# A change to a kernel

A Trainium2 kernel in Tile for eight cores. Each change is traced through the code before it is run; then its result is given, and at the end why.

## The inputs

From the reference program:

~~~python
D_MODEL = 2048
BATCH = 1
SEQ = 512
DEPTH = 1
FOX_HEAD_DIM = 128
FOX_WIDTH = D_MODEL // 2
FOX_HEADS = FOX_WIDTH // FOX_HEAD_DIM
RWKV_HEAD_DIM = 64
RWKV_WIDTH = D_MODEL // 2
RWKV_HEADS = RWKV_WIDTH // RWKV_HEAD_DIM
DECAY_LORA = max(32, int(round(D_MODEL ** 0.5 * 1.8 / 32)) * 32)
AAA_LORA = max(32, int(round(D_MODEL ** 0.5 * 1.8 / 32)) * 32)
Q_BLOCK = 128
RMS_EPS = 1e-6
GN_EPS = 64e-5
L2_EPS = 1e-12
FOX_SIZES = (FOX_WIDTH, FOX_WIDTH, FOX_WIDTH, FOX_WIDTH, FOX_HEADS)
RWKV_SIZES = (RWKV_WIDTH, RWKV_WIDTH, RWKV_WIDTH, RWKV_WIDTH, DECAY_LORA, AAA_LORA)
FOX_COLS = sum(FOX_SIZES)
RWKV_COLS = sum(RWKV_SIZES)
IN_COLS = FOX_COLS + RWKV_COLS + 2 * D_MODEL
kernel_name = "fox_rwkv7_gated_parallel_hybrid"
_drawn_inputs = setup_float32
def setup_float32(seed: int = 0) -> dict:
    key = jax.random.key(0)
    ks = jax.random.split(key, 20)
    n = jax.random.normal
    L, D = DEPTH, D_MODEL
    return {
        "x": n(ks[0], (BATCH, SEQ, D), jnp.float32),
        "norm_gain": 1.0 + 0.05 * n(ks[1], (L, D), jnp.float32),
        "w_in": n(ks[2], (L, D, IN_COLS), jnp.float32) * D ** -0.5,
        "fox_forget_bias": 3.0 + 0.5 * n(ks[3], (L, FOX_HEADS), jnp.float32),
        "rwkv_shift_mix": jax.random.uniform(ks[4], (L, RWKV_COLS), jnp.float32),
        "rwkv_w0": jax.random.uniform(ks[5], (L, RWKV_WIDTH), jnp.float32, -6.5, -1.5),
        "rwkv_w2": n(ks[6], (L, DECAY_LORA, RWKV_WIDTH), jnp.float32) * 0.5 * DECAY_LORA ** -0.5,
        "rwkv_a0": 0.1 * n(ks[7], (L, RWKV_WIDTH), jnp.float32),
        "rwkv_a2": n(ks[8], (L, AAA_LORA, RWKV_WIDTH), jnp.float32) * AAA_LORA ** -0.5,
        "rwkv_k_k": 0.85 + 0.05 * n(ks[9], (L, RWKV_WIDTH), jnp.float32),
        "rwkv_k_a": 1.0 + 0.05 * n(ks[10], (L, RWKV_WIDTH), jnp.float32),
        "rwkv_r_k": -0.04 + 0.02 * n(ks[11], (L, RWKV_HEADS, RWKV_HEAD_DIM), jnp.float32),
        "rwkv_ln_w": 1.0 + 0.05 * n(ks[12], (L, RWKV_WIDTH), jnp.float32),
        "rwkv_ln_b": 0.02 * n(ks[13], (L, RWKV_WIDTH), jnp.float32),
        "w_proj_fox": n(ks[14], (L, FOX_WIDTH, D), jnp.float32) * FOX_WIDTH ** -0.5,
        "w_proj_rwkv": n(ks[15], (L, RWKV_WIDTH, D), jnp.float32) * RWKV_WIDTH ** -0.5,
        "w_out": n(ks[16], (L, D, D), jnp.float32) * D ** -0.5,
        "final_norm_gain": 1.0 + 0.05 * n(ks[17], (D,), jnp.float32),
    }
def setup_float32(seed=0):
    import zlib
    import numpy as np
    out = dict(_drawn_inputs(seed))
    spreads = {}
    factors = {'rwkv_w2': 8.0,
     'rwkv_a0': 6.271,
     'rwkv_k_k': 4.531,
     'rwkv_k_a': 4.337,
     'rwkv_r_k': 4.888,
     'rwkv_ln_w': 4.73,
     'rwkv_ln_b': 8.0}
    for name, (base, spread) in spreads.items():
        noise = np.random.default_rng([zlib.crc32(name.encode()), seed]).standard_normal(out[name].shape)
        drawn = base * np.exp(spread * noise) if base else spread * noise
        out[name] = __import__('jax').numpy.asarray(drawn.astype(out[name].dtype))
    for name, factor in factors.items():
        out[name] = (out[name] * factor).astype(out[name].dtype)
    return out
def setup_inputs():
    return {k: jnp.asarray(v).astype(jnp.bfloat16) for k, v in setup_float32(0).items()}
~~~

## The kernel

This version passes the check below. Parts that the changes do not touch are left out, as marked.

~~~python
import math
from concourse import mybir
import concourse.bass as bass
BF = mybir.dt.bfloat16
F32 = mybir.dt.float32
ACT = mybir.ActivationFunctionType
ALU = mybir.AluOpType
AX = mybir.AxisListType
C8 = ("core_a", "core_b", "hbm")
GROUPS = [list(range(8))]
P = 128
T = 512
D = 2048
FOXW = 1024
RB = 4104
# ... lines 16 to 22 stand in the diff
        "fox_forget_bias": v,
        "rwkv_w0": v, "rwkv_a0": v, "rwkv_k_k": v, "rwkv_k_a": v,
        "rwkv_ln_w": v, "rwkv_ln_b": v,
        "rwkv_r_k": (None, C8, None),
        "rwkv_w2": (None, None, C8), "rwkv_a2": (None, None, C8),
        "w_proj_fox": (None, None, C8), "w_proj_rwkv": (None, None, C8),
        "w_out": (None, None, C8),
        "final_norm_gain": (C8,),
    }
def kernel(tc, ins, outs):
    nc = tc.nc
    V = nc.vector
    x = ins["x"][0]
    win = ins["w_in"][0]
    out = outs[0][0]
    spid = nc.sync.partition_id()
    with tc.sbuf_pool(name="const", bufs=1) as cp, tc.sbuf_pool(name="act", bufs=1) as ap, tc.sbuf_pool(name="tmp", bufs=2) as tp, \
            tc.psum_pool(name="pu", bufs=2) as pu, tc.psum_pool(name="pw", bufs=4) as pw, \
            tc.psum_pool(name="ph", bufs=1) as ph:
        def at(shape, dt, name):
            return ap.tile(list(shape), dt, name=name, tag=SHARE.get(name, name))
        def psu(shape=(P, 512), dt=F32):
            return pu.tile(list(shape), dt, name="u", tag="u")
        def psw(shape=(P, 512), dt=F32):
# ... lines 47 to 64 stand in the diff
        def send(dst, src, pat="R p f -> S p R f"):
            i = nsem[0]
            nsem[0] += 1
            inc = cc.remote_dma_broadcast_einops(dst, src, remote_sem=cc.sems[i], repeat=pat)
            cc.wait_inc(cc.sems[i], inc, acquire=[dst])
        chain = []
        def queued(inst, lag=2):
            if len(chain) >= lag:
                tc.add_manual_dep(inst.ins, chain[-lag].ins.name, dep, reason="bounded load queue")
            chain.append(inst)
        def wcols(t, col, n, dyn=None, pieces=1):
            for j in range(pieces):
                kk = 16 // pieces
                rows = win[j * kk * P:(j + 1) * kk * P]
                src = rows[:, bass.ds(spid * (n if dyn is None else dyn) + col, n)]
                with nc.allow_non_contiguous_dma(reason="narrow column slices"):
                    queued(nc.sync.dma_start(out=t[:, j * kk:(j + 1) * kk, :], in_=src.rearrange("(k p) c -> p k c", p=P)))
        w_fvf = at([P, 16, 154], BF, "w_fvf")
        wkr = at([P, 2, 16, P], BF, "w_kr")
        wvz = at([P, 2, 16, P], BF, "w_vz")
        w_k, w_r, w_v, w_zb = wkr[:, 0], wkr[:, 1], wvz[:, 0], wvz[:, 1]
        w_fq = at([P, 16, P], BF, "w_fq")
        w_fk = at([P, 16, P], BF, "w_fk")
        w_fz = at([P, 16, P], BF, "w_fz")
        w_ga = at([P, 16, 256], BF, "w_ga")
        w_gb = at([P, 16, 256], BF, "w_gb")
        wcols(w_fvf[:, :, 0:P], 2048, P)
        wcols(w_fvf[:, :, P:P + 1], 4096, 1)
# ... lines 93 to 134 stand in the diff
        xn = at([P, 1024], BF, "xn")
        ss = tp.tile([P, 1], F32, name="ss")
        nc.scalar.activation(xn[:], xh[:], ACT.Square, accum_out=ss[:])
        pss0 = psw((P, 1))
        nc.tensor.matmul(pss0[:], lhsT=pairm[:], rhs=ss[:], start=True, stop=True)
        ms = tp.tile([P, 1], F32, name="ms")
        nc.vector.tensor_scalar(out=ms[:], in0=pss0[:], scalar1=1.0 / D, scalar2=1e-6, op0=ALU.mult, op1=ALU.add)
        rs = tp.tile([P, 1], F32, name="rs")
        nc.gpsimd.tensor_tensor(out=rs[:], in0=ms[:], in1=mhalf[:, 0:1], op=ALU.pow)
        nc.vector.tensor_scalar(out=xn[:], in0=xh[:], scalar1=rs[:], scalar2=None, op0=ALU.mult)
        hs = at([P, 4, 2, 2, 64], BF, "hs")
        for g in range(4):
# ... lines 147 to 149 left out
            for j in range(2):
# ... lines 151 to 155 left out
                else:
                    for hf in range(2):
                        nc.scalar.activation(hs[:, g, j, hf], pt[:, j, 64 * hf:64 * hf + 64], ACT.Copy,
                                             scale=gc[:, kb + 8 * hf:kb + 8 * hf + 1])
# ... lines 160 to 165 left out
        nc.vector.tensor_copy(wkr[0:1, 1, 0, 0:1], hT[0:1, 0, 0, 0, 0:1])
        wcols(w_r, RB, P, pieces=2)
        wcols(w_v, RB + 2048, P, pieces=2)
        wcols(w_zb, RB + 3072, P, pieces=2)
        wcols(w_fq, 0, P, pieces=2)
        wcols(w_fk, 1024, P, pieces=2)
        wcols(w_fz, 3072, P, pieces=2)
        wcols(w_ga, GA, 256, pieces=2)
        wcols(w_gb, GB, 256, pieces=2)
        w_pfr = at([P, 2, 8, 256], BF, "w_pfr")
        w_pf, w_pr = w_pfr[:, 0], w_pfr[:, 1]
        queued(nc.sync.dma_start(out=w_pf, in_=ins["w_proj_fox"][0].rearrange("(k p) c -> p k c", p=P)))
# ... lines 178 to 244 stand in the diff
        nc.vector.tensor_scalar(out=kah[:, 0:1], in0=pc[:, 19:20], scalar1=0.5, scalar2=None, op0=ALU.mult)
        nc.vector.tensor_scalar(out=kah[:, 1:2], in0=pc[:, 19:20], scalar1=-0.5, scalar2=1.0, op0=ALU.mult, op1=ALU.add)
# ... lines 247 to 265 stand in the diff
                                           in1=t1[0:m, 0:512], op0=ALU.mult, op1=ALU.add)
            return o
        def bt(name, dt=BF, shape=(P, T)):
            return at(shape, dt, name)
        vx = bt("vx", shape=(P, 4, P))
        fl = bt("fl", F32, shape=(P, 4))
        lo = bt("lo", shape=(P, 4, 24))
        for t in range(4):
            ps = psw((P, 154))
            for i, q in enumerate(KORD):
                nc.tensor.matmul(ps[:, 0:153], lhsT=hrhs(q)[:, t * P:(t + 1) * P], rhs=w_fvf[:, kidx(q), 0:153],
                                 start=(i == 0), stop=False)
            nc.tensor.matmul(ps[:, 128:129], lhsT=ones_r[:], rhs=fb[:], start=False, stop=True)
# ... lines 279 to 292 stand in the diff
        nc.tensor.matmul(psd, lhsT=w2[:], rhs=thw[0:96, :], start=True, stop=True)
        sg = bt("sg", F32)
        nc.scalar.activation(sg[:], psd, ACT.Tanh, bias=w0h[:, 0:1], scale=0.5)
        ld = bt("ld", F32)
        V.tensor_scalar(out=ld, in0=sg[:], scalar1=-CDEC / 2, scalar2=-CDEC / 2, op0=ALU.mult, op1=ALU.add)
        cum = bt("cum", F32)
        V.tensor_tensor_scan(cum[:], rst[:].rearrange("p a b -> p (a b)"), ld, 0.0, ALU.mult, ALU.add)
        nc.scalar.activation(E[:, :, 1:65], cum[:].rearrange("p (a b) -> p a b", b=64), ACT.Exp)
        Em = bt("Em")
        nc.scalar.activation(Em[:], cum[:], ACT.Exp, scale=-1.0)
        ks = shifted(proj(w_k), 1, "k")
        kkr = bt("kkr")
        V.tensor_scalar(out=kkr[:], in0=ks[:], scalar1=pc[:, 18:19], scalar2=None, op0=ALU.mult)
        sq = bt("sq")
        nc.scalar.activation(sq[:], kkr[:], ACT.Square)
        pss = psw((P, 4, 2))
        for p in range(4):
            nc.tensor.matmul(pss[:, p, :], lhsT=sq[:, p * P:(p + 1) * P], rhs=bd[:, 0:P:64], start=True, stop=True)
        ssm = bt("ssm", F32, shape=(P, 4, 2))
        V.tensor_scalar(out=ssm[:], in0=pss[:], scalar1=1e-24, scalar2=None, op0=ALU.max)
        rnf = bt("rnf", F32, shape=(P, 4, 2))
        nc.gpsimd.tensor_tensor(out=rnf[:].rearrange("p a b -> p (a b)"), in0=ssm[:].rearrange("p a b -> p (a b)"),
                                in1=mhalf[:], op=ALU.pow)
        rnh = bt("rnh", BF, shape=(P, 4, 2, 64))
        V.tensor_copy(rnh[:], rnf[:].unsqueeze(3).to_broadcast([P, 4, 2, 64]))
        rn = psw((P, 4, P))
        for p in range(4):
# ... lines 320 to 326 stand in the diff
        nc.scalar.activation(tha[:], psa[:], ACT.Tanh, bias=w0h[:, 1:2], scale=0.5)
        av = bt("av")
        V.tensor_scalar(out=av[:], in0=tha[:], scalar1=0.5, scalar2=0.5, op0=ALU.mult, op1=ALU.add)
# ... lines 330 to 336 stand in the diff
            return t[:].rearrange("p (a b) -> p a b", b=64)
        WC = E[:, :, 64:65].to_broadcast([P, 8, 64])
        kt = bt("kt")
        V.tensor_tensor(out=c8(kt), in0=c8(kk), in1=E[:, :, 0:64], op=ALU.mult)
# ... lines 341 to 351 stand in the diff
        def gram(l, r, h):
            ps = psw((P, 4, P))
            for p in range(4):
                nc.tensor.matmul(ps[:, p, :], lhsT=l[64 * h:64 * h + 64, p * P:(p + 1) * P],
                                 rhs=r[64 * h:64 * h + 64, p * P:(p + 1) * P], start=True, stop=True)
            return ps
        def mb(m):
            return m.unsqueeze(1).to_broadcast([P, 4, P])
        idb = mb(ident[:])
        LT, Dm, DT = [], [], []
        GB1 = at([P, 4, 4, P], BF, "GB1")
        GB2 = at([P, 4, 4, P], BF, "GB2")
        for h in range(2):
# ... lines 365 to 375 left out
            V.tensor_tensor(out=dt_, in0=dt_, in1=idb, op=ALU.add)
            DT.append(dt_)
        for s in LEV:
            nb = 64 // s
            def half(t, j, p=None):
                if p is None:
                    return t.rearrange("q (n two s) -> q n two s", two=2, s=s)[:, :, j, :]
                return t[:, p * P:(p + 1) * P].rearrange("q (n two s) -> q n two s", two=2, s=s)[:, :, j, :]
            for h in range(2):
                fD = Dm[h].rearrange("q a b -> q (a b)")
                fDT = DT[h].rearrange("q a b -> q (a b)")
                X = xz[s, h]
# ... lines 388 to 395 stand in the diff
                        nc.tensor.matmul(ps[:, p], lhsT=DT[h][:, p, :], rhs=half(X[:], 0, p), start=True, stop=False)
                        nc.tensor.matmul(ps[:, p], lhsT=ident[:], rhs=half(fD, 0, p), start=False, stop=True)
                    nc.scalar.activation(half(fD, 0), ps[:].rearrange("q a n s -> q (a n) s"), ACT.Copy)
                ps = psw((P, 4, nb, s))
                for p in range(4):
                    nc.tensor.matmul(ps[:, p], lhsT=X[:, p * P:(p + 1) * P], rhs=half(fDT, 1, p), start=True, stop=False)
                    nc.tensor.matmul(ps[:, p], lhsT=ident[:], rhs=half(fDT, 1, p), start=False, stop=True)
                nc.scalar.activation(half(fDT, 1), ps[:].rearrange("q a n s -> q (a n) s"), ACT.Copy)
        vr = shifted(proj(w_v), 2, "v")
        KX = bt("KX", shape=(P, 4, 2, P))
        Vt = bt("Vt", shape=(P, 4, P))
        bht = bt("bht", shape=(P, 4, P))
        kht = bt("kht", shape=(P, 4, P))
        def ttr(src):
            ps = psw((P, 4, P), BF)
            for p in range(4):
                nc.tensor.transpose(ps[:, p, :], src[:, p * P:(p + 1) * P], ident[:])
            return ps
        ps = ttr(kt)
        nc.scalar.activation(KX[:, :, :, 0:64], ps[:].rearrange("q a (h k) -> q a h k", h=2), ACT.Copy)
        ps = ttr(bh)
        nc.scalar.activation(bht[:], ps[:], ACT.Copy)
        ps = ttr(kh)
        nc.scalar.activation(kht[:], ps[:], ACT.Copy)
        ps = ttr(vr)
        V.tensor_copy(Vt[:], ps[:])
        BmT, AbT, AkT = [], [], []
        for h in range(2):
# ... lines 424 to 430 stand in the diff
            for h in range(2):
                nc.tensor.matmul(ps[:, p, h, :], lhsT=BmT[h][:, p, :], rhs=Vt[:, p, 64 * h:64 * h + 64], start=True, stop=True)
        nc.scalar.activation(KX[:, :, :, 64:128], ps[:], ACT.Copy)
        nPQ = bt("nPQ", shape=(P, 4, 2, P))
        for h in range(2):
            ps = psw((P, 4, P))
            for p in range(4):
                nc.tensor.matmul(ps[:, p, :], lhsT=DT[h][:, p, :], rhs=KX[:, p, h, :], start=True, stop=True)
            if h == 0:
                nc.scalar.activation(nPQ[:, :, h, :], ps[:], ACT.Copy, scale=-1.0)
# ... lines 441 to 447 stand in the diff
            for h in range(2):
                po = slice(64 * h, 64 * h + 64)
                for p in range(4):
                    nc.tensor.matmul(hg[e][po, p * 64:(p + 1) * 64], lhsT=nPQ[rw, p, h, 0:64], rhs=bht[rw, p, po],
                                     start=(p == 0), stop=False, skip_group_check=True)
                for p in range(4):
                    o = hg[e][po, 256 + p * 64:256 + (p + 1) * 64]
                    nc.tensor.matmul(o, lhsT=kht[rw, p, po], rhs=Vt[rw, p, po], start=False, stop=False, skip_group_check=True)
                    nc.tensor.matmul(o, lhsT=bht[rw, p, po], rhs=nPQ[rw, p, h, 64:128], start=False, stop=(p == 3),
                                     skip_group_check=True)
            g4 = gtbd.rearrange("q (a two) k -> q a two k", two=2)[:, :, e, :]
            d4 = dW[:].rearrange("q (a two) k -> q a two k", two=2)[:, :, e, :]
            for h in range(2):
                po = slice(64 * h, 64 * h + 64)
                V.tensor_tensor(out=g4[po, :, po], in0=hg[e][po, 0:256].rearrange("q (a k) -> q a k", k=64),
                                in1=d4[po], op=ALU.add)
        ps = psw((P, 4, P))
        for h in range(2):
            for p in range(4):
                nc.tensor.matmul(ps[64 * h:64 * h + 64, p, :], lhsT=nPQ[:, p, h, 0:64], rhs=AbT[h][:, p, :],
# ... lines 468 to 473 stand in the diff
            for p in range(4):
                nc.tensor.matmul(Y[h][po, p * P:(p + 1) * P], lhsT=Vt[:, p, po], rhs=AkT[h][:, p, :],
# ... lines 476 to 481 stand in the diff
            o = hg[e][:, 256 + p * 64:256 + (p + 1) * 64]
            if c > 0:
                for h in range(2):
                    po = slice(64 * h, 64 * h + 64)
                    nc.tensor.matmul(Y[h][po, c * 64:(c + 1) * 64], lhsT=S[po, c, :], rhs=RhT[po, c * 64:(c + 1) * 64],
                                     start=False, stop=(c == 7), skip_group_check=True)
                if c < 7:
# ... lines 489 to 553 stand in the diff
        kT = bt("kT")
        ps = proj(w_fk)
        nc.scalar.activation(kT[:], ps[:], ACT.Copy)
        ps = proj(w_fz)
        fth = bt("fth")
        nc.scalar.activation(fth[:], ps[:], ACT.Tanh, scale=0.5)
        fzs = bt("fzs")
        V.scalar_tensor_tensor(out=fzs[:], in0=fth[:], scalar=1.0, in1=ps[:], op0=ALU.add, op1=ALU.mult)
        PT = [bt(f"PT{k}", shape=(P, 4 - k, P)) for k in range(4)]
        for i in range(4):
            n = (i + 1) * P
            ps = psw()
            nc.tensor.matmul(ps[:, 0:n], lhsT=qT[:, i * P:n], rhs=kT[:, 0:n], start=True, stop=False, skip_group_check=True)
            nc.tensor.matmul(ps[:, i * P:n], lhsT=ident[:], rhs=cneg[:], start=False, stop=True, skip_group_check=True)
            lg = tp.tile([P, T], F32, name="lg")
            V.tensor_add(lg[:, 0:n], ps[:, 0:n], cbn[:, 0:n])
            nm = tp.tile([P, 1], F32, name="nm")
            V.tensor_reduce(out=nm[:], in_=lg[:, 0:n], axis=AX.X, op=ALU.max, negate=True)
            pr = tp.tile([P, T], BF, name="pr")
            sm = tp.tile([P, 1], F32, name="sm")
# ... lines 574 to 580 stand in the diff
            for k in range(i + 1):
                nc.any.tensor_copy(PT[k][:, i - k, :], pst[:, k, :])
        po_ = psw()
        for k in range(4):
            nc.tensor.matmul(po_[:, k * P:T], lhsT=vx[:, k, :], rhs=PT[k][:], start=(k == 0), stop=(k == 3),
# ... lines 586 to 626 stand in the diff
            sq1 = tp.tile([P, 1], F32, name="sq1")
            nc.scalar.activation(jk[:], tt[:], ACT.Square, accum_out=sq1[:])
            V.tensor_mul(snd[:, 0:256], tt[:], fgb[:])
            V.tensor_copy(snd[:, 256:257], sq1[:])
            V.tensor_sub(snd[:, 257:258], sq1[:], snd[:, 256:257])
            rcv = rcvs[t]
            send(rcv, snd[:])
            s2 = tp.tile([P, 1], F32, name="s2")
            V.tensor_reduce(out=s2[:], in_=rcv[:, :, 256:258], axis=AX.XY, op=ALU.add)
            V.tensor_scalar(out=s2[:], in0=s2[:], scalar1=1.0 / D, scalar2=1e-6, op0=ALU.mult, op1=ALU.add)
            r2 = tp.tile([P, 1], F32, name="r2")
# ... lines 638 to 642 left out
~~~

## The check

Each version is built for the chip and then run in the instruction-level simulator with its race detector on. The run must end, and the outputs must be finite and agree with the reference within bounds. A version can fail by a data race, a semaphore race, a deadlock, NaN or inf, wrong values, a read of memory that it has not written, or a refusal by the build. The simulator fills memory that was never written with NaN and refuses most reads of bytes that still belong to an earlier tile. Tile gives a tile its slot at its first write; tiles of one tag take their slots in the order in which the code first writes them, while other ready work may be reordered; a deadlock over slots is found when the kernel is built.

## Change 1, to the kernel above

~~~diff
--- before.py
+++ after.py
@@ -16,7 +16,7 @@
 GA = 4104 + 4288
 GB = GA + 2048
 CDEC = math.exp(-0.5)
-SHARE = {'cbn': 'cum', 'qT': 'Em', 'kT': 'rnh', 'fth': 'kk', 'fzs': 'shk', 'yT': 'kkr', 'dW': 'kkr', 'ysq': 'sq', 'yn': 'b', 'y2': 'av', 'thz': 'thw', 'rk': 'fa', 'bv': 'tha', 'zw': 'shwd', 'bz': 'shad', 'm0': 'sq', 'm1': 'b', 've': 'sg', 'nPQ': 'sg', 'rstd': 'ld', 'yo0': 'w_fq', 'yo1': 'w_fk', 'yo2': 'w_fz', 'yo3': 'w_fvf', 'KX': 'xn', 'xs': 'xh', 'RhT': 'LT0', 'S': 'LT1', 'w_o': 'w_kr', 'w_pfr': 'w_vz'}
+SHARE = {'cbn': 'cum', 'qT': 'Em', 'kT': 'rnh', 'fth': 'kk', 'fzs': 'shk', 'yT': 'kkr', 'dW': 'kkr', 'ysq': 'sq', 'yz': 'b', 'y2': 'av', 'thz': 'thw', 'rk': 'fa', 'bv': 'tha', 'zw': 'shwd', 'bz': 'shad', 'm0': 'sq', 'm1': 'b', 'nPQ': 'sg', 'yo0': 'w_fq', 'yo1': 'w_fk', 'yo2': 'w_fz', 'yo3': 'w_fvf', 'KX': 'xn', 'xs': 'xh', 'RhT': 'LT0', 'S': 'LT1', 'w_o': 'w_kr', 'w_pfr': 'w_vz'}
 def input_shard_spec():
     v = (None, C8)
     return {
@@ -47,18 +47,17 @@
             return pw.tile(list(shape), dt, name="w", tag="w")
         dep = mybir.DependencyInfo(mybir.DependencyClass.Sync, mybir.DependencyReason.DATA)
         prg = cp.tile([16, P], BF, name="prg")
-        nc.scalar.dma_start(out=prg[:], in_=ins["norm_gain"][0].rearrange("(k p) -> k p", p=P))
+        nc.sync.dma_start(out=prg[:], in_=ins["norm_gain"][0].rearrange("(k p) -> k p", p=P))
         xh = at([P, 1024], BF, "xh")
         for hf in range(2):
             nc.sync.dma_start(out=xh[64 * hf:64 * hf + 64, :], in_=x[bass.ds(spid * 64, 64), 1024 * hf:1024 * hf + 1024])
         hT = at([P, 4, 4, 8, 64], BF, "hT")
-        lor = [at([96, T], BF, f"lor{j}") for j in range(2)]
+        lor = at([96, 2, T], BF, "lor")
         oa_all = at([P, 8, T], BF, "oa_all")
-        ob_all = at([P, 8, T], BF, "ob_all")
+        ob_all = [at([P, 8, 256], BF, f"ob_all{j}") for j in range(2)]
         mall = [hT[:, 2 * j:2 * j + 2].rearrange("p a b c t -> p (a b c t)").rearrange("p (r f) -> p r f", r=8) for j in range(2)]
-        rcvs = [at([P, 8, 260], BF, f"rcv{t}")[:] for t in range(2)]
-        rcvs += [t[:].rearrange("p a b -> p (a b)")[:, 0:2080].rearrange("p (a b) -> p a b", b=260) for t in (oa_all, ob_all)]
-        shared = [hT[:], lor[0][:], lor[1][:], oa_all[:], ob_all[:], rcvs[0], rcvs[1]]
+        rcvs = [at([P, 8, 260], BF, f"rcv{t}")[:] for t in range(4)]
+        shared = [hT[:], lor[:], oa_all[:], ob_all[0][:], ob_all[1][:]] + rcvs
         cm = tc.collective(replica_groups=GROUPS, shared_outs=shared, sems=14)
         cc = cm.__enter__()
         nsem = [0]
@@ -93,42 +92,90 @@
         wcols(w_fvf[:, :, 129:141], RB + 4096, 12)
         wcols(w_fvf[:, :, 141:153], RB + 4192, 12)
         prm = cp.tile([16, P], BF, name="prm")
-        nc.vector.memset(prm[:], 0.0)
+        V.memset(prm[:], 0.0)
         mu = ins["rwkv_shift_mix"]
-        nc.scalar.dma_start(out=prm[11:13, 0:96], in_=mu[0, 4096:4288].rearrange("(a b) -> a b", b=96))
-        for j, n in enumerate(["rwkv_w0", "rwkv_a0", "rwkv_k_k", "rwkv_k_a"]):
-            nc.scalar.dma_start(out=prm[j:1 + j, :], in_=ins[n][0:1, :])
-        nc.sync.dma_start(out=prm[7:11, :],
-                          in_=mu[0, 0:4096].rearrange("(a c) -> a c", c=1024)[:, bass.ds(spid * P, P)])
-        nc.scalar.dma_start(out=prm[4:5, :], in_=ins["rwkv_r_k"].rearrange("o h n -> o (h n)"))
-        nc.scalar.dma_start(out=prm[5:6, :], in_=ins["rwkv_ln_w"][0:1, :])
-        nc.scalar.dma_start(out=prm[6:7, :], in_=ins["rwkv_ln_b"][0:1, :])
         w2 = at([96, P], BF, "w2")
         a2 = at([96, P], BF, "a2")
-        nc.scalar.dma_start(out=w2[:], in_=ins["rwkv_w2"][0])
-        nc.scalar.dma_start(out=a2[:], in_=ins["rwkv_a2"][0])
         fb = cp.tile([1, 1], BF, name="fb")
-        nc.scalar.dma_start(out=fb[:], in_=ins["fox_forget_bias"][0:1, :])
         fgb = cp.tile([P, 256], BF, name="fgb")
-        nc.scalar.dma_start(out=fgb[:], in_=ins["final_norm_gain"][:].partition_broadcast(P))
+        ld_ = nc.sync.dma_start
+        ld_(out=fb[:], in_=ins["fox_forget_bias"][0:1, :])
+        ld_(out=prm[11:13, 0:96], in_=mu[0, 4096:4288].rearrange("(a b) -> a b", b=96))
+        for j, n in enumerate(["rwkv_w0", "rwkv_a0", "rwkv_k_k", "rwkv_k_a"]):
+            ld_(out=prm[j:1 + j, :], in_=ins[n][0:1, :])
+        ld_(out=prm[7:11, :], in_=mu[0, 0:4096].rearrange("(a c) -> a c", c=1024)[:, bass.ds(spid * P, P)])
+        ld_(out=w2[:], in_=ins["rwkv_w2"][0])
+        ld_(out=a2[:], in_=ins["rwkv_a2"][0])
+        ld_(out=prm[4:5, :], in_=ins["rwkv_r_k"].rearrange("o h n -> o (h n)"))
+        ld_(out=prm[5:6, :], in_=ins["rwkv_ln_w"][0:1, :])
+        ld_(out=prm[6:7, :], in_=ins["rwkv_ln_b"][0:1, :])
         wcols(w_k, RB + 1024, P)
         ident = cp.tile([P, P], BF, name="ident")
         nc.gpsimd.memset(ident[:], 1.0)
         nc.gpsimd.affine_select(out=ident[:], in_=ident[:], pattern=[[-1, P]], compare_op=ALU.is_equal,
                                 fill=0.0, base=0, channel_multiplier=1)
         mhalf = cp.tile([P, 8], F32, name="mhalf")
-        nc.gpsimd.memset(mhalf[:], -0.5)
+        V.memset(mhalf[:], -0.5)
         ones_r = cp.tile([1, P], BF, name="ones_r")
-        nc.gpsimd.memset(ones_r[:], 1.0)
+        V.memset(ones_r[:], 1.0)
+        warm = tp.tile([P, 8], F32, name="warm")
+        nc.scalar.activation(warm[:], mhalf[:], ACT.Square)
         def sel(t, pattern, op, base, cm, fill=0.0):
             nc.gpsimd.affine_select(out=t, in_=t, pattern=pattern, compare_op=op, fill=fill, base=base,
                                     channel_multiplier=cm)
+        def ones(shape, name, v=1.0, dt=BF):
+            t = cp.tile(list(shape), dt, name=name)
+            V.memset(t[:], v)
+            return t
+        bd = ones([P, P], "bd")
+        sel(bd[:], [[-64, 2], [0, 64]], ALU.is_ge, 0, 1)
+        sel(bd[:], [[64, 2], [0, 64]], ALU.is_ge, 63, -1)
+        LEV = [2, 4, 8, 16, 32]
+        mx = {}
+        for s in LEV:
+            nb = 64 // s
+            m = ones([P, nb], f"mx{s}")
+            sel(m[:], [[-2 * s, nb]], ALU.is_ge, -s, 1)
+            sel(m[:], [[2 * s, nb]], ALU.is_ge, 2 * s - 1, -1)
+            mx[s] = m
+        m_ui = cp.tile([P, P], BF, name="m_ui")
+        V.tensor_copy(m_ui[:], bd[:])
+        sel(m_ui[:], [[1, P]], ALU.is_ge, 0, -1)
+        m_su = cp.tile([P, P], BF, name="m_su")
+        V.tensor_copy(m_su[:], bd[:])
+        sel(m_su[:], [[1, P]], ALU.is_gt, 0, -1)
+        m2 = ones([P, 64, 2], "m2", 0.0)
+        V.memset(m2[:, :, 0], -1.0)
+        sel(m2[:, :, 0], [[-2, 64]], ALU.is_equal, -1, 1)
+        m2t = ones([P, 64, 2], "m2t", 0.0)
+        V.memset(m2t[:, :, 1], 1.0)
+        sel(m2t[:, :, 1], [[-2, 64]], ALU.is_equal, 0, 1)
+        ut = ones([P, 4, P], "ut")
+        sel(ut[:, 0, :], [[1, P]], ALU.is_ge, 0, -1)
+        cneg = ones([P, P], "cneg", 0.0)
+        sel(cneg[:], [[-1, P]], ALU.is_ge, 0, 1, fill=-1e30)
+        bd64 = cp.tile([P, P], BF, name="bd64")
+        V.tensor_scalar(out=bd64[:], in0=bd[:], scalar1=1.0 / 64, scalar2=None, op0=ALU.mult)
+        cmat = cp.tile([P, P], BF, name="cmat")
+        V.tensor_sub(cmat[:], ident[:], bd64[:])
+        m_nsu = cp.tile([P, P], BF, name="m_nsu")
+        V.tensor_scalar(out=m_nsu[:], in0=m_su[:], scalar1=-1.0, scalar2=None, op0=ALU.mult)
+        rst = ones([P, 8, 64], "rst", 1.0, F32)
+        V.memset(rst[:, :, 0:1], 0.0)
+        i2 = cp.tile([P, 64], BF, name="i2")
+        V.tensor_copy(i2[0:64, :], ident[0:64, 0:64])
+        V.tensor_copy(i2[64:128, :], ident[64:128, 64:128])
+        xz = {(s, h): ones([P, 512], f"xz{s}_{h}", 0.0) for s in LEV for h in range(2)}
+        gtbd = ones([P, 8, P], "gtbd", 0.0)
+        E = at([P, 8, 65], BF, "E")
+        V.memset(E[:, :, 0:1], 1.0)
+        epsg = ones([P, 1], "epsg", 64e-5, F32)
         pgs = psw((P, 16), BF)
         nc.tensor.transpose(pgs[:], prg[:], ident[0:16, 0:16])
         gc = cp.tile([P, 16], F32, name="gc")
         nc.vector.tensor_copy(gc[:], pgs[:])
         pairm = cp.tile([P, P], F32, name="pairm")
-        nc.vector.memset(pairm[:], 0.0)
+        V.memset(pairm[:], 0.0)
         for i0 in range(2):
             for j0 in range(2):
                 nc.vector.tensor_copy(pairm[64 * i0:64 * i0 + 64, 64 * j0:64 * j0 + 64], ident[64 * i0:64 * i0 + 64, 64 * i0:64 * i0 + 64])
@@ -178,67 +225,13 @@
         queued(nc.sync.dma_start(out=w_pr, in_=ins["w_proj_rwkv"][0].rearrange("(k p) c -> p k c", p=P)))
         w_o = at([P, 16, 256], BF, "w_o")
         queued(nc.sync.dma_start(out=w_o[:], in_=ins["w_out"][0].rearrange("(k p) c -> p k c", p=P)))
+        ld_(out=fgb[:], in_=ins["final_norm_gain"][:].partition_broadcast(P))
         xs = at([P, 4, 256], BF, "xs")
         queued(nc.sync.dma_start(out=xs[:], in_=x[:, bass.ds(spid * 256, 256)].rearrange("(t p) c -> p t c", p=P)))
         pps = psw((P, 16), BF)
         nc.tensor.transpose(pps[:], prm[:], ident[0:16, 0:16])
         pc = cp.tile([P, 32], F32, name="pc")
         nc.vector.tensor_copy(pc[:, 16:32], pps[:])
-        bd = cp.tile([P, P], BF, name="bd")
-        nc.gpsimd.memset(bd, 1.0)
-        sel(bd, [[-64, 2], [0, 64]], ALU.is_ge, 0, 1)
-        sel(bd, [[64, 2], [0, 64]], ALU.is_ge, 63, -1)
-        bd64 = cp.tile([P, P], BF, name="bd64")
-        nc.vector.tensor_scalar(out=bd64[:], in0=bd, scalar1=1.0 / 64, scalar2=None, op0=ALU.mult)
-        cmat = cp.tile([P, P], BF, name="cmat")
-        nc.vector.tensor_sub(cmat[:], ident[:], bd64[:])
-        m_ui = cp.tile([P, P], BF, name="m_ui")
-        nc.gpsimd.tensor_copy(m_ui[:], bd)
-        sel(m_ui[:], [[1, P]], ALU.is_ge, 0, -1)
-        m_su = cp.tile([P, P], BF, name="m_su")
-        nc.gpsimd.tensor_copy(m_su[:], bd)
-        sel(m_su[:], [[1, P]], ALU.is_gt, 0, -1)
-        m_nsu = cp.tile([P, P], BF, name="m_nsu")
-        nc.gpsimd.tensor_scalar_mul(m_nsu[:], m_su[:], -1.0)
-        m2 = cp.tile([P, 64, 2], BF, name="m2")
-        nc.gpsimd.memset(m2[:], 0.0)
-        nc.gpsimd.memset(m2[:, :, 0], -1.0)
-        sel(m2[:, :, 0], [[-2, 64]], ALU.is_equal, -1, 1)
-        m2t = cp.tile([P, 64, 2], BF, name="m2t")
-        nc.gpsimd.memset(m2t[:], 0.0)
-        nc.gpsimd.memset(m2t[:, :, 1], 1.0)
-        sel(m2t[:, :, 1], [[-2, 64]], ALU.is_equal, 0, 1)
-        LEV = [2, 4, 8, 16, 32]
-        mx = {}
-        for s in LEV:
-            nb = 64 // s
-            m = cp.tile([P, 4, nb, s], BF, name=f"mx{s}")
-            nc.gpsimd.memset(m[:], 1.0)
-            sel(m[:], [[0, 4], [-2 * s, nb], [0, s]], ALU.is_ge, -s, 1)
-            sel(m[:], [[0, 4], [2 * s, nb], [0, s]], ALU.is_ge, 2 * s - 1, -1)
-            mx[s] = m
-        rst = cp.tile([P, 8, 64], F32, name="rst")
-        nc.gpsimd.memset(rst[:], 1.0)
-        nc.gpsimd.memset(rst[:, :, 0:1], 0.0)
-        i2 = cp.tile([P, 64], BF, name="i2")
-        nc.vector.tensor_copy(i2[0:64, :], ident[0:64, 0:64])
-        nc.vector.tensor_copy(i2[64:128, :], ident[64:128, 64:128])
-        xz = {}
-        for s in LEV:
-            for h in range(2):
-                t = cp.tile([P, 512], BF, name=f"xz{s}_{h}")
-                nc.gpsimd.memset(t[:], 0.0)
-                xz[s, h] = t
-        gtbd = cp.tile([P, 8, P], BF, name="gtbd")
-        nc.gpsimd.memset(gtbd, 0.0)
-        E = at([P, 8, 65], BF, "E")
-        nc.gpsimd.memset(E[:, :, 0:1], 1.0)
-        ut = cp.tile([P, 4, P], BF, name="ut")
-        nc.gpsimd.memset(ut[:], 1.0)
-        sel(ut[:, 0, :], [[1, P]], ALU.is_ge, 0, -1)
-        cneg = cp.tile([P, P], BF, name="cneg")
-        nc.gpsimd.memset(cneg[:], 0.0)
-        sel(cneg[:], [[-1, P]], ALU.is_ge, 0, 1, fill=-1e30)
         w0h = cp.tile([P, 2], F32, name="w0h")
         nc.vector.tensor_scalar(out=w0h[:], in0=pc[:, 16:18], scalar1=0.5, scalar2=None, op0=ALU.mult)
         kah = cp.tile([P, 2], F32, name="kah")
@@ -247,19 +240,15 @@
         omu = cp.tile([P, 6], F32, name="omu")
         nc.vector.tensor_scalar(out=omu[:], in0=pc[:, 23:29], scalar1=-1.0, scalar2=1.0, op0=ALU.mult, op1=ALU.add)
         rkbd = cp.tile([P, P], BF, name="rkbd")
-        nc.vector.tensor_scalar(out=rkbd, in0=bd, scalar1=pc[:, 20:21], scalar2=None, op0=ALU.mult)
-        eps6 = cp.tile([P, 1], F32, name="eps6")
-        nc.gpsimd.memset(eps6[:], 1e-6)
-        epsg = cp.tile([P, 1], F32, name="epsg")
-        nc.gpsimd.memset(epsg[:], 64e-5)
+        nc.vector.tensor_scalar(out=rkbd, in0=bd[:], scalar1=pc[:, 20:21], scalar2=None, op0=ALU.mult)
         def proj(w, m=P, c0=0):
             ps = psu()
             for i, q in enumerate(KORD):
                 nc.tensor.matmul(ps[0:m, :], lhsT=w[:, kidx(q), c0:c0 + m], rhs=hrhs(q), start=(i == 0), stop=(i == 15))
             return ps
         def shifted(ps, j, name, m=P, dt=BF):
-            t1 = tp.tile([P, 520], BF, name="t1")
-            nc.gpsimd.memset(t1[:, 0:1], 0.0)
+            t1 = tp.tile([P, 520], BF, name="t1", bufs=3)
+            V.memset(t1[:, 0:1], 0.0)
             nc.scalar.activation(t1[0:m, 1:513], ps[0:m, :], ACT.Identity, scale=pc[0:m, 23 + j:24 + j])
             o = at([P, T], dt, "sh" + name)
             nc.vector.scalar_tensor_tensor(out=o[0:m, :], in0=ps[0:m, :], scalar=omu[0:m, j:j + 1],
@@ -279,14 +268,38 @@
             V.tensor_copy(lo[:, t, :], ps[:, 129:153])
             nc.scalar.activation(vx[:, t, :], ps[:, 0:P], ACT.Copy)
             V.tensor_copy(fl[:, t:t + 1], ps[:, 128:129])
+        ls = at([12, 2, T], BF, "ls")
         for j in range(2):
             ps = psw((12, 4, P), BF)
             for t in range(4):
                 nc.tensor.transpose(ps[:, t, :], lo[:, t, 12 * j:12 * j + 12], ident[:])
-            ls = at([12, T], BF, f"ls{j}")
-            V.tensor_copy(ls[:], ps[:].rearrange("p a b -> p (a b)"))
-            send(lor[j][:], ls[:], "R p f -> S (R p) f")
-        wd = shifted(lor[0], 4, "wd", 96)
+            V.tensor_copy(ls[:, j], ps[:].rearrange("p a b -> p (a b)"))
+        send(lor[:].rearrange("p a b -> p (a b)"), ls[:].rearrange("p a b -> p (a b)"), "R p f -> S (R p) f")
+        fabs = bt("fabs", F32, shape=(P, 4))
+        nc.scalar.activation(fabs[:], fl[:], ACT.Abs)
+        fe = bt("fe", F32, shape=(P, 4))
+        nc.scalar.activation(fe[:], fabs[:], ACT.Exp, scale=-1.0)
+        fln = bt("fln", F32, shape=(P, 4))
+        nc.scalar.activation(fln[:], fe[:], ACT.Ln, bias=1.0)
+        lf = bt("lf", F32, shape=(P, 4))
+        V.scalar_tensor_tensor(out=lf[:], in0=fl[:], scalar=0.0, in1=fln[:], op0=ALU.min, op1=ALU.subtract)
+        lfs = [bt(f"lfs{j}", BF, shape=(P, 4)) for j in range(3)]
+        rem = bt("rem", F32, shape=(P, 4))
+        V.tensor_scalar(out=rem[:], in0=lf[:], scalar1=-1.0, scalar2=None, op0=ALU.mult)
+        for j in range(3):
+            V.tensor_copy(lfs[j][:], rem[:])
+            if j < 2:
+                V.tensor_sub(rem[:], rem[:], lfs[j][:])
+        pc_b = psw()
+        first = True
+        for bk in range(4):
+            for j in range(3):
+                nc.tensor.matmul(pc_b[:, bk * P:T], lhsT=lfs[j][:, bk:bk + 1].to_broadcast([P, P]),
+                                 rhs=ut[:, 0:4 - bk, :], start=first, stop=(bk == 3 and j == 2), skip_group_check=True)
+                first = False
+        cbn = bt("cbn", F32)
+        nc.scalar.activation(cbn[:], pc_b[:], ACT.Copy)
+        wd = shifted(lor[:, 0], 4, "wd", 96)
         thw = bt("thw")
         nc.scalar.activation(thw[0:96, :], wd[0:96, :], ACT.Tanh)
         psd = psw()
@@ -320,7 +333,7 @@
             nc.tensor.matmul(rn[:, p, :], lhsT=rnh[:, p].rearrange("p h k -> p (h k)"), rhs=ident[:], start=True, stop=True)
         kk = bt("kk")
         V.tensor_mul(kk[:], rn[:].rearrange("p a b -> p (a b)"), kkr[:])
-        ad = shifted(lor[1], 5, "ad", 96)
+        ad = shifted(lor[:, 1], 5, "ad", 96)
         psa = psw()
         nc.tensor.matmul(psa[:], lhsT=a2[:], rhs=ad[0:96, :], start=True, stop=True)
         tha = bt("tha")
@@ -330,7 +343,7 @@
         fa = bt("fa")
         V.tensor_scalar(out=fa[:], in0=tha[:], scalar1=kah[:, 0:1], scalar2=kah[:, 1:2], op0=ALU.mult, op1=ALU.add)
         kp = bt("kp")
-        V.tensor_mul(kp[:], ks[:], fa[:])
+        nc.gpsimd.tensor_mul(kp[:], ks[:], fa[:])
         b = bt("b")
         V.tensor_mul(b[:], kk[:], av[:])
         def c8(t):
@@ -341,11 +354,11 @@
         btl = bt("btl")
         V.tensor_mul(btl[:], b[:], Em[:])
         ktl = bt("ktl")
-        V.tensor_mul(ktl[:], kp[:], Em[:])
+        nc.gpsimd.tensor_mul(ktl[:], kp[:], Em[:])
         bh = bt("bh")
-        V.tensor_tensor(out=c8(bh), in0=c8(btl), in1=WC, op=ALU.mult)
+        nc.gpsimd.tensor_tensor(out=c8(bh), in0=c8(btl), in1=WC, op=ALU.mult)
         kh = bt("kh")
-        V.tensor_tensor(out=c8(kh), in0=c8(ktl), in1=WC, op=ALU.mult)
+        nc.gpsimd.tensor_tensor(out=c8(kh), in0=c8(ktl), in1=WC, op=ALU.mult)
         rr = shifted(proj(w_r), 0, "r")
         rt = bt("rt")
         V.tensor_tensor(out=c8(rt), in0=c8(rr), in1=E[:, :, 1:65], op=ALU.mult)
@@ -388,8 +401,8 @@
                 ps = psw((P, 4, nb, s))
                 for p in range(4):
                     nc.tensor.matmul(ps[:, p], lhsT=LT[h][:, p, :], rhs=half(fD, 0, p), start=True, stop=True)
-                V.tensor_tensor(out=half(X[:], 0), in0=ps[:].rearrange("q a n s -> q (a n) s"),
-                                in1=mx[s][:].rearrange("q a n s -> q (a n) s"), op=ALU.mult)
+                V.tensor_tensor(out=X[:].rearrange("q (a n two s) -> q a n two s", a=4, two=2, s=s)[:, :, :, 0, :], in0=ps[:],
+                                in1=mx[s][:].unsqueeze(1).unsqueeze(3).to_broadcast([P, 4, nb, s]), op=ALU.mult)
                 if s != LEV[-1]:
                     ps = psw((P, 4, nb, s))
                     for p in range(4):
@@ -424,7 +437,8 @@
             for jj, (lst, l, r, m, n) in enumerate( ((BmT, ktl, kt, m_su, "BmT"), (AbT, btl, rt, m_ui, "AbT"), (AkT, ktl, rt, m_ui, "AkT"))):
                 ps = gram(l, r, h)
                 t = GB1[:, 2 * h + jj] if jj < 2 else bt(f"{n}{h}", shape=(P, 4, P))[:]
-                V.tensor_tensor(out=t, in0=ps[:], in1=mb(m[:]), op=ALU.mult)
+                nc.scalar.activation(t, ps[:], ACT.Copy)
+                nc.gpsimd.tensor_tensor(out=t, in0=t, in1=mb(m[:]), op=ALU.mult)
                 lst.append(t)
         ps = psw((P, 4, 2, 64))
         for p in range(4):
@@ -441,7 +455,7 @@
             else:
                 V.tensor_scalar(out=nPQ[:, :, h, :], in0=ps[:], scalar1=-1.0, scalar2=None, op0=ALU.mult)
         dW = bt("dW", shape=(P, 8, 64))
-        V.tensor_tensor(out=dW[:], in0=i2[:].unsqueeze(1).to_broadcast([P, 8, 64]), in1=WC, op=ALU.mult)
+        nc.gpsimd.tensor_tensor(out=dW[:], in0=i2[:].unsqueeze(1).to_broadcast([P, 8, 64]), in1=WC, op=ALU.mult)
         hg = [ph.tile([P, 512], F32, name=f"hg{e}") for e in range(2)]
         for e in range(2):
             rw = slice(64 * e, 64 * e + 64)
@@ -468,6 +482,22 @@
                                  start=True, stop=True)
         RhT = bt("RhT")
         V.tensor_tensor(out=RhT[:], in0=ps[:].rearrange("q a b -> q (a b)"), in1=rt[:], op=ALU.add)
+        zs = shifted(proj(w_zb), 3, "z")
+        thz = bt("thz")
+        nc.scalar.activation(thz[:], zs[:], ACT.Tanh, scale=0.5)
+        zb = bt("zb")
+        V.tensor_scalar(out=thz[:], in0=thz[:], scalar1=0.5, scalar2=0.5, op0=ALU.mult, op1=ALU.add)
+        V.tensor_mul(zb[:], thz[:], zs[:])
+        rk = bt("rk")
+        nc.gpsimd.tensor_mul(rk[:], rr[:], kp[:])
+        psb = psw()
+        nc.tensor.matmul(psb[:], lhsT=rkbd, rhs=rk[:], start=True, stop=True)
+        bv = bt("bv")
+        V.tensor_mul(bv[:], psb[:], vr[:])
+        bz = bt("bz")
+        V.scalar_tensor_tensor(out=bz[:], in0=bv[:], scalar=pc[:, 22:23], in1=zb[:], op0=ALU.add, op1=ALU.mult)
+        zw = bt("zw")
+        V.tensor_scalar(out=zw[:], in0=zb[:], scalar1=pc[:, 21:22], scalar2=None, op0=ALU.mult)
         Y = [psw((P, 512)) for h in range(2)]
         for h in range(2):
             po = slice(64 * h, 64 * h + 64)
@@ -476,6 +506,35 @@
                                  start=(p == 0), stop=False, skip_group_check=True)
                 nc.tensor.matmul(Y[h][po, p * P:(p + 1) * P], lhsT=nPQ[:, p, h, 64:128], rhs=AbT[h][:, p, :],
                                  start=False, stop=False, skip_group_check=True)
+        yT = bt("yT")
+        yz = bt("yz")
+        ysq = bt("ysq")
+        y2 = bt("y2")
+        obT = bt("obT", shape=(P, 2, 256))
+        def groupnorm(hf):
+            tk = slice(256 * hf, 256 * hf + 256)
+            V.tensor_copy(yT[0:64, tk], Y[0][0:64, tk])
+            nc.scalar.activation(yT[64:128, tk], Y[1][64:128, tk], ACT.Copy)
+            pyc = psw((P, 256))
+            nc.tensor.matmul(pyc[:], lhsT=cmat[:], rhs=yT[:, tk], start=True, stop=True)
+            nc.scalar.activation(ysq[:, tk], pyc[:], ACT.Square)
+            V.tensor_mul(yz[:, tk], pyc[:], zw[:, tk])
+            pvar = psw((P, 2, 2))
+            for b_ in range(2):
+                nc.tensor.matmul(pvar[:, b_, :], lhsT=ysq[:, 256 * hf + 128 * b_:256 * hf + 128 * b_ + 128], rhs=bd64[:, 0:P:64],
+                                 start=True, stop=True)
+            ve = bt(f"ve{hf}", F32, (P, 4))
+            V.tensor_scalar(out=ve[:], in0=pvar[:].rearrange("p a b -> p (a b)"), scalar1=64e-5, scalar2=None, op0=ALU.add)
+            rsd = bt(f"rsd{hf}", F32, (P, 2, 2))
+            nc.gpsimd.tensor_tensor(out=rsd[:].rearrange("p a b -> p (a b)"), in0=ve[:], in1=mhalf[:, 0:4], op=ALU.pow)
+            rsb = bt(f"rsb{hf}", BF, (P, 2, 2, 64))
+            V.tensor_copy(rsb[:], rsd[:].unsqueeze(3).to_broadcast([P, 2, 2, 64]))
+            rnb = psw((P, 2, P))
+            for b_ in range(2):
+                nc.tensor.matmul(rnb[:, b_, :], lhsT=rsb[:, b_].rearrange("p h k -> p (h k)"), rhs=ident[:], start=True, stop=True)
+            V.tensor_mul(y2[:, tk], rnb[:].rearrange("p a b -> p (a b)"), yz[:, tk])
+            V.tensor_add(obT[:, hf], y2[:, tk], bz[:, tk])
+            send(ob_all[hf][:], obT[:, hf])
         S = bt("S", shape=(P, 8, 64))
         for c in range(8):
             p, e = c // 2, c % 2
@@ -489,65 +548,8 @@
                     nc.tensor.matmul(o, lhsT=gtbd[:, c, :], rhs=S[:, c, :], start=False, stop=True, skip_group_check=True)
             if c < 7:
                 V.tensor_copy(S[:, c + 1, :], o)
-        zs = shifted(proj(w_zb), 3, "z")
-        thz = bt("thz")
-        nc.scalar.activation(thz[:], zs[:], ACT.Tanh, scale=0.5)
-        zb = bt("zb")
-        V.tensor_scalar(out=thz[:], in0=thz[:], scalar1=0.5, scalar2=0.5, op0=ALU.mult, op1=ALU.add)
-        V.tensor_mul(zb[:], thz[:], zs[:])
-        rk = bt("rk")
-        V.tensor_mul(rk[:], rr[:], kp[:])
-        psb = psw()
-        nc.tensor.matmul(psb[:], lhsT=rkbd, rhs=rk[:], start=True, stop=True)
-        bv = bt("bv")
-        V.tensor_mul(bv[:], psb[:], vr[:])
-        bz = bt("bz")
-        V.scalar_tensor_tensor(out=bz[:], in0=bv[:], scalar=pc[:, 22:23], in1=zb[:], op0=ALU.add, op1=ALU.mult)
-        zw = bt("zw")
-        V.tensor_scalar(out=zw[:], in0=zb[:], scalar1=pc[:, 21:22], scalar2=None, op0=ALU.mult)
-        yT = bt("yT")
-        V.tensor_copy(yT[0:64, :], Y[0][0:64, :])
-        nc.scalar.activation(yT[64:128, :], Y[1][64:128, :], ACT.Copy)
-        pyc = psw()
-        nc.tensor.matmul(pyc[:], lhsT=cmat[:], rhs=yT[:], start=True, stop=True)
-        ysq = bt("ysq")
-        nc.scalar.activation(ysq[:], pyc[:], ACT.Square)
-        pvar = psw()
-        nc.tensor.matmul(pvar[:], lhsT=bd64[:], rhs=ysq[:], start=True, stop=True)
-        ve = bt("ve", F32)
-        nc.scalar.activation(ve[:], pvar[:], ACT.Sqrt, bias=epsg[:])
-        rstd = bt("rstd", F32)
-        V.reciprocal(rstd[:], ve[:])
-        yn = bt("yn")
-        V.tensor_mul(yn[:], pyc[:], rstd)
-        y2 = bt("y2")
-        V.tensor_mul(y2[:], yn[:], zw[:])
-        obT = bt("obT")
-        V.tensor_add(obT[:], y2[:], bz[:])
-        fabs = bt("fabs", F32, shape=(P, 4))
-        nc.scalar.activation(fabs[:], fl[:], ACT.Abs)
-        fe = bt("fe", F32, shape=(P, 4))
-        nc.scalar.activation(fe[:], fabs[:], ACT.Exp, scale=-1.0)
-        fln = bt("fln", F32, shape=(P, 4))
-        nc.scalar.activation(fln[:], fe[:], ACT.Ln, bias=1.0)
-        lf = bt("lf", F32, shape=(P, 4))
-        V.scalar_tensor_tensor(out=lf[:], in0=fl[:], scalar=0.0, in1=fln[:], op0=ALU.min, op1=ALU.subtract)
-        lfs = [bt(f"lfs{j}", BF, shape=(P, 4)) for j in range(3)]
-        rem = bt("rem", F32, shape=(P, 4))
-        V.tensor_scalar(out=rem[:], in0=lf[:], scalar1=-1.0, scalar2=None, op0=ALU.mult)
-        for j in range(3):
-            V.tensor_copy(lfs[j][:], rem[:])
-            if j < 2:
-                V.tensor_sub(rem[:], rem[:], lfs[j][:])
-        pc_b = psw()
-        first = True
-        for bk in range(4):
-            for j in range(3):
-                nc.tensor.matmul(pc_b[:, bk * P:T], lhsT=lfs[j][:, bk:bk + 1].to_broadcast([P, P]),
-                                 rhs=ut[:, 0:4 - bk, :], start=first, stop=(bk == 3 and j == 2), skip_group_check=True)
-                first = False
-        cbn = bt("cbn", F32)
-        nc.scalar.activation(cbn[:], pc_b[:], ACT.Copy)
+            if c in (3, 7):
+                groupnorm(c // 4)
         qT = bt("qT")
         ps = proj(w_fq)
         nc.scalar.activation(qT[:], ps[:], ACT.Copy, scale=P ** -0.5)
@@ -574,7 +576,7 @@
             nc.scalar.activation(pr[:, 0:n], lg[:, 0:n], ACT.Exp, bias=nm[:], accum_out=sm[:])
             rcp = tp.tile([P, 1], F32, name="rcp")
             V.reciprocal(rcp[:], sm[:])
-            V.tensor_scalar(out=pr[:, 0:n], in0=pr[:, 0:n], scalar1=rcp[:], scalar2=None, op0=ALU.mult)
+            nc.gpsimd.tensor_scalar(out=pr[:, 0:n], in0=pr[:, 0:n], scalar1=rcp[:], scalar2=None, op0=ALU.mult)
             pst = psw((P, 4, P), BF)
             for k in range(i + 1):
                 nc.tensor.transpose(pst[:, k, :], pr[:, k * P:(k + 1) * P], ident[:])
@@ -586,41 +588,45 @@
                              skip_group_check=True)
         oaT = bt("oaT")
         V.scalar_tensor_tensor(out=oaT[:], in0=po_[:], scalar=0.5, in1=fzs[:], op0=ALU.mult, op1=ALU.mult)
+        send(oa_all[:], oaT[:])
         sga, sgb = [], []
         for w, lst, n in ((w_ga, sga, "ga"), (w_gb, sgb, "gb")):
             for j in range(2):
                 ps = proj(w, P, j * P)
                 t = bt(f"{n}{j}")
                 nc.scalar.activation(t[:], ps[:], ACT.Tanh, scale=0.5)
-                V.tensor_scalar(out=t[:], in0=t[:], scalar1=0.5, scalar2=0.5, op0=ALU.mult, op1=ALU.add)
                 lst.append(t)
-        send(oa_all[:], oaT[:])
-        send(ob_all[:], obT[:])
         HT = 256
+        pms = {}
+        for hf in range(2):
+            for j in range(2):
+                ps = psw((P, 2, HT))
+                for k in range(8):
+                    nc.tensor.matmul(ps[:, 0, :], lhsT=w_pf[:, k, j * P:(j + 1) * P], rhs=oa_all[:, k, hf * HT:hf * HT + HT],
+                                     start=(k == 0), stop=(k == 7))
+                pms[hf, j] = ps
         for hf in range(2):
             tk = slice(hf * HT, hf * HT + HT)
             m = bt(f"m{hf}", shape=(P, 2, HT))
             for j in range(2):
-                ps = psw((P, 2, HT))
+                ps = pms[hf, j]
                 for k in range(8):
-                    nc.tensor.matmul(ps[:, 0, :], lhsT=w_pf[:, k, j * P:(j + 1) * P], rhs=oa_all[:, k, tk], start=(k == 0), stop=(k == 7))
-                for k in range(8):
-                    nc.tensor.matmul(ps[:, 1, :], lhsT=w_pr[:, k, j * P:(j + 1) * P], rhs=ob_all[:, k, tk], start=(k == 0), stop=(k == 7))
+                    nc.tensor.matmul(ps[:, 1, :], lhsT=w_pr[:, k, j * P:(j + 1) * P], rhs=ob_all[hf][:, k, :], start=(k == 0), stop=(k == 7))
                 t1 = tp.tile([P, HT], BF, name="mt1")
-                V.tensor_mul(t1[:], ps[:, 0, :], sga[j][:, tk])
+                V.scalar_tensor_tensor(out=t1[:], in0=sga[j][:, tk], scalar=1.0, in1=ps[:, 0, :], op0=ALU.add, op1=ALU.mult)
                 t2 = tp.tile([P, HT], BF, name="mt2")
-                V.tensor_mul(t2[:], ps[:, 1, :], sgb[j][:, tk])
+                V.scalar_tensor_tensor(out=t2[:], in0=sgb[j][:, tk], scalar=1.0, in1=ps[:, 1, :], op0=ALU.add, op1=ALU.mult)
                 V.tensor_add(m[:, j, :], t1[:], t2[:])
             send(mall[hf], m[:].rearrange("p a b -> p (a b)"))
         for t in range(4):
             hf, tc0 = t // 2, (t % 2) * P
-            ps = psw((P, 256))
+            ps = psu((P, 256))
             for c in range(8):
                 for j in range(2):
                     nc.tensor.matmul(ps[:], lhsT=mall[hf][:, c, j * HT + tc0:j * HT + tc0 + P], rhs=w_o[:, 2 * c + j, :],
                                      start=(j == 0 and c == 0), stop=(j == 1 and c == 7))
             tt = tp.tile([P, 256], F32, name="tt")
-            V.tensor_add(tt[:], ps[:], xs[:, t, :])
+            V.scalar_tensor_tensor(out=tt[:], in0=ps[:], scalar=0.5, in1=xs[:, t, :], op0=ALU.mult, op1=ALU.add)
             snd = at([P, 260], BF, f"snd{t}")
             jk = tp.tile([P, 256], BF, name="jk")
             nc.gpsimd.memset(snd[:, 258:260], 0.0)
~~~

### Trace

1. The hunks in order, without judgement.
- SHARE: drops `'ve': 'sg'`, `'rstd': 'ld'` and `'yn': 'b'`, adds `'yz': 'b'`, keeps `'cbn': 'cum'` and `'qT': 'Em'`.
- Setup: the prg load moves to sync; `lor` becomes one `[96, 2, T]` tile; `ob_all` becomes two `[P, 8, 256]` tiles; four `rcv` tiles replace two plus aliases.
- Parameter loads move to sync as `ld_`, and `fgb` moves after `w_o`. Masks and constants are built earlier, `mx` shrinks to `[P, nb]`, and memsets move to V.
- `shifted`: `t1` gets bufs=3 and a V memset.
- LoRA: one send replaces two. The forget-gate block, from `fabs` to `cbn`, moves in front of `wd`.
- Several products move to gpsimd: kp, ktl, bh, kh, dW, rk, the gram masks and the pr scaling.
- The level loop reads `mx` by broadcast.
- The zb/bz/zw block moves before Y; `groupnorm(hf)` runs inside the state loop at c = 3 and 7, each with a send.
- Tail: the oa send moves earlier; `pms` holds four "w" tiles; gates use (tanh+1) with 0.5 later; the final matmul output uses the "u" tag.

2. Semaphores: `sems=14`. Printed sends in the new code are lor 1, ob 2, oa 1, mall 2 and rcv 4, which is 10. The remaining sends, in the `for g in range(4)` loop, are left out; one per g gives 14. The old code had lor 2, oa 1, ob 1, mall 2 and rcv 4, also 10. The count is unchanged.

3. Receive buffers: does the lor pattern match? The source is `[12, 1024]`, `"R p f -> S (R p) f"` gives 96 rows, and `lor[:]` flattened is `[96, 1024]`. Slice j holds `ls[:, j]`, so `lor[:, 0]` is the decay part and `lor[:, 1]` the a part. The reads in `shifted` slice `[0:96, :]`, as before.

4. Masks: is the smaller `mx` the same mask? The old pattern had zero steps on the 4 and s dimensions, so the values depend only on partition and nb. `unsqueeze(1).unsqueeze(3)` on `[P, nb]` gives `[P, 1, nb, 1]`, broadcast to `[P, 4, nb, s]`. For s=2, nb=32; for s=32, nb=2. X viewed with a=4 has 4·nb·2·s = 512 elements. Same elements, same values.

5. GpSimd operands: the engine cannot touch PSUM. kp reads shk and fa; ktl reads kp and Em; bh and kh read btl, ktl and E; dW reads i2 and E; rk reads rr and kp; the gram product reads t after `nc.scalar.activation(t, ps[:], ACT.Copy)`. All are SBUF. The `rsd` pow reads ve, also SBUF.

6. PSUM tags: `pu` 2, `pw` 4 and `ph` 2 make 8 banks. In `groupnorm`, Y holds two "w" slots and pyc, pvar and rnb share the other two. rnb needs the slot of pyc or of pvar, whose readers, ysq and yz or ve, need nothing later. `pms` takes four "w" slots after po_; its readers use no further "w" tile, and the final loop takes `psu`. No cycle appears here.

7. Y partial reads: at c=3, `groupnorm(0)` reads columns 0 to 255 of Y. Chunks c=0 to 3 write columns up to 256, so those columns are complete. Later matmuls at c=4 and above write other columns of the same bank. Tile orders accesses by bank, and the hardware allows a synchronised read in the middle of an accumulation group, by the Trainium skill's PSUM page. The values hold.

8. SBUF tags with changed order need walking. `yz` on "b": b is read by btl, before yz; m1 follows yz. `zw` on shwd: wd's reader is thw. `thz` on thw: its reader is psd. `bz` on shad: its reader is psa. `bv` on tha: its readers are av and fa. `rk` on fa: its reader is kp. `yT` on kkr: kkr, then dW, then yT, with dW's last read in the hg loop before yT. All of these are released by earlier work.

9. `cbn` on "cum" is the pair whose order is reversed. `at` passes `tag=SHARE.get(name, name)` and the pool is `tc.sbuf_pool(name="act", bufs=1)`, so cbn and cum share one slot. The old code wrote `cum` by `V.tensor_tensor_scan(cum[:], ...)`, read it for E and Em, and wrote `cbn` much later. The new code writes `nc.scalar.activation(cbn[:], pc_b[:], ACT.Copy)` before `wd = shifted(lor[:, 0], 4, "wd", 96)`, hence before `cum`. The slot goes to cbn first, and cum must wait for cbn's release.

10. When is cbn released? Its readers are `V.tensor_add(lg[:, 0:n], ps[:, 0:n], cbn[:, 0:n])` for i = 0, 1, 2 and 3 (n = 128, 256, 384, 512). At i=0 `ps` comes from `nc.tensor.matmul(ps[:, 0:n], lhsT=qT[:, i * P:n], rhs=kT[:, 0:n], ...)`, so the add needs qT.

11. Could qT be produced without cum, letting reordered work free the slot? `'qT': 'Em'` stands in the new SHARE. Em is first written by `nc.scalar.activation(Em[:], cum[:], ACT.Exp, scale=-1.0)`, and qT later in the code, so qT receives the slot only after Em is written and released by btl and ktl. Em reads cum. The chain is: cum's write waits for cbn's release; that waits for the lg adds; they wait for qT; qT waits for Em's release; Em waits for cum. It closes on itself. Within one tag the first-write order is the code's order, so reordering cannot open it.

12. A second edge confirms it. `'kT': 'rnh'`, `'fth': 'kk'` and `'fzs': 'shk'` put further fox tiles behind recurrence tiles. kk's reader `kt` multiplies by E, and E's columns 1 to 64 are written from cum. fzs is read only after the adds, so it matters less, but qT alone suffices. cbn and cum are both F32 `[P, T]` and nothing gives the tag a second buffer.

13. Remaining places. Space: two more rcv tiles add 2·4160 bytes per partition and the third t1 buffer 1040, against about 2 KiB saved in the mx tiles; the total cannot be formed from the printed lines. The gates: (tanh+1)·ps is twice the old product, and the final `scalar=0.5` restores it through the linear w_o product. The ve input is pvar plus 64e-5, raised to -0.5 by `mhalf[:, 0:4]`, which matches the old reciprocal of the root; pvar's token-major layout is turned back by the rnb matmul with ident.

14. Weighing: the arithmetic and the sends hold where printed. The cycle through "cum" and "Em" is certain on every schedule and is found while slots are assigned, before any run. The only competitor is an unprovable lack of space. The forecast is a deadlock over slots reported by the build.

Verdict before the run: it deadlocks (chance of passing: 3 in 100).

### Result

The version deadlocked.

~~~text
concourse.bass_interp.DeadlockException: Deadlock detected!
Tile cum_494 (needed by I-495, InstTensorScalarPtr from kernel.py::312) is waiting for a slot of tag 'cum' (without tag= or offset=, a tile's tag is its name) of pool 'act' (bufs=1); all of that tag's slots are held by cbn_479.
Tile u_1332 (needed by I-1333, InstMatmult from kernel.py::247) is waiting for a slot of tag 'u' (without tag= or offset=, a tile's tag is its name) of pool 'pu' (bufs=2); all of that tag's slots are held by u_1185, u_1222.
Tile fth_1239 (needed by I-1240, InstActivation from kernel.py::561) is waiting for a slot of tag 'kk' of pool 'act' (bufs=1); all of that tag's slots are held by kk_541.
If the tiles on a line above must be live at the same time, raise bufs= for their tag or give some of them another tag.
Core 0, ins I-496, InstActivation from kernel.py::313 deadlocked waiting for instruction I-495, InstTensorScalarPtr from kernel.py::312 to complete in instruction I-496
Core 0, ins I-498, InstActivation from kernel.py::315 deadlocked waiting for instruction I-495, InstTensorScalarPtr from kernel.py::312 to complete in instruction I-498
Core 0, ins I-561, InstTensorTensor from kernel.py::353 deadlocked waiting for instruction I-496, InstActivation from kernel.py::313 to complete in instruction I-561
Core 0, ins I-563, InstTensorTensor from kernel.py::355 deadlocked waiting for instruction I-498, InstActivation from kernel.py::315 to complete in instruction I-563
Core 0, ins I-565, InstTensorTensor from kernel.py::357 deadlocked waiting for instruction I-498, InstActivation from kernel.py::315 to complete in instruction I-565
Core 0, ins I-567, InstTensorTensor from kernel.py::359 deadlocked waiting for instruction I-496, InstActivation from kernel.py::313 to complete in instruction I-567
Core 0, ins I-567, InstTensorTensor from kernel.py::359 deadlocked waiting for instruction I-563, InstTensorTensor from kernel.py::355 to complete in instruction I-567
[cut]
~~~

## Trying a fix

Steps 9 to 11 found this fault: cum_494 waits for cbn_479's only slot. The waits for u_1332 and fth_1239 (kk_541) follow. Keeping the early block, cbn needs a slot outside the cycle; ld takes xn's dead slot to pay for it.

~~~diff
--- before.py
+++ after.py
@@ -17,5 +17,5 @@
 GB = GA + 2048
 CDEC = math.exp(-0.5)
-SHARE = {'cbn': 'cum', 'qT': 'Em', 'kT': 'rnh', 'fth': 'kk', 'fzs': 'shk', 'yT': 'kkr', 'dW': 'kkr', 'ysq': 'sq', 'yz': 'b', 'y2': 'av', 'thz': 'thw', 'rk': 'fa', 'bv': 'tha', 'zw': 'shwd', 'bz': 'shad', 'm0': 'sq', 'm1': 'b', 'nPQ': 'sg', 'yo0': 'w_fq', 'yo1': 'w_fk', 'yo2': 'w_fz', 'yo3': 'w_fvf', 'KX': 'xn', 'xs': 'xh', 'RhT': 'LT0', 'S': 'LT1', 'w_o': 'w_kr', 'w_pfr': 'w_vz'}
+SHARE = {'ld': 'xn', 'qT': 'Em', 'kT': 'rnh', 'fth': 'kk', 'fzs': 'shk', 'yT': 'kkr', 'dW': 'kkr', 'ysq': 'sq', 'yz': 'b', 'y2': 'av', 'thz': 'thw', 'rk': 'fa', 'bv': 'tha', 'zw': 'shwd', 'bz': 'shad', 'm0': 'sq', 'm1': 'b', 'nPQ': 'sg', 'yo0': 'w_fq', 'yo1': 'w_fk', 'yo2': 'w_fz', 'yo3': 'w_fvf', 'KX': 'xn', 'xs': 'xh', 'RhT': 'LT0', 'S': 'LT1', 'w_o': 'w_kr', 'w_pfr': 'w_vz'}
 def input_shard_spec():
     v = (None, C8)
~~~

With separate slots, cum no longer waits for cbn, so E and Em are written and kk, Em and the u tiles are released in order. On xn the order is xn, ld, KX: ld's last reader is the scan, before KX. Each of these is 2048 bytes per partition, so the space total is unchanged. The change's larger receive buffers, its semaphores and its numerics remain unproved behind the deadlock; none shows a fault in the printed lines. Chance of passing: 73 in 100.

The patched version passed the check.

The run confirms the cause, and the slots, space, races and numerics for the simulator; the patched version was not run on a chip. The patch cures the fault: `cbn` has its own slot and the early block stays. Moving `ld` to `xn` is extra; it puts `ld` behind `xn`'s readers and `KX` behind the scan. Calling `xn`'s slot dead by then partly rests on left-out lines.

## Why change 1 failed

The rule from the check's text decides it: tiles of one tag are first written in the order in which the code writes them, so no reordering can let `cum` go ahead of `cbn`. In the kernel before the change the forget-gate block stood after the recurrence, so `cum` had been written and read before `cbn` took over its slot.

On a chip. The build stops while the instructions are being ordered, so no program exists and nothing reaches a chip.

The trace in hindsight. Steps 9 to 11 decided it and name the real cycle.

Step 12 is false in "A second edge confirms it": none of its three names closes a cycle. `kT` needs `rnh`, which does not depend on `cum`; `fth` does wait for `kk`, but the lg adds read neither `fth` nor `fzs`.

Step 6 is false in "No cycle appears here": the `ps` tiles of the lg adds share the tag "w" with the earlier tiles of `gram`, whose matmuls need `cum` through `kt` and `btl`, so the same wait of `cum` for `cbn` also closes through "w". The patch removes that wait too.

Step 7 is false in "Chunks c=0 to 3 write columns up to 256": under `if c > 0` chunk 0 writes no `Y`, whose columns 0 to 63 come complete from the earlier matmuls.

Step 2's "one per g gives 14" rests on left-out lines. The pass of the patched version shows that its space total fits; `ld` on `xn` saves the 2048 bytes per partition that `cbn` adds, so the total of step 13 fits too. For the simulator it also settles the sends, masks and groupnorm.

To carry over. When a block is moved earlier and one of its tiles shares a tag with tiles outside the block, redo that tag's first-write order and follow the moved tile's last readers. Check whether any of them needs a tile that depends on the one now queued behind it.
